# A change to a kernel

A Trainium2 kernel in raw Bass. Each change is traced through the code before it is run; then its result is given, and at the end why.

## The inputs

From the reference program:

~~~python
D_MODEL = 1024
BATCH = 1
SEQ = 512
DEPTH = 1
CHUNK = 64
Q_BLOCK = 128
MIX_WIDTH = D_MODEL
POOL_WIDTH = MIX_WIDTH // 2
POOL_WINDOWS = (2, 4, 8, 16)
POOL_GROUPS = len(POOL_WINDOWS)
POOL_GROUP_DIM = POOL_WIDTH // POOL_GROUPS
ATTN_WIDTH = MIX_WIDTH - POOL_WIDTH
DIFF_HEAD_DIM = 64
V_HEAD_DIM = 2 * DIFF_HEAD_DIM
N_DIFF_HEADS = ATTN_WIDTH // V_HEAD_DIM
IN_WIDTH = POOL_WIDTH + 3 * ATTN_WIDTH
D_FF = 2816
CONV_WIDTH = 3
ROPE_THETA = 10000.0
EPS = 1e-6
PLE_DIM = 256
ATT_HEADS = 8
ATT_HEAD_DIM = 64
KV_LATENT = 128
IDX_HEADS = 8
IDX_HEAD_DIM = 64
TOPK_MAX = 256
ATT_SCALE = ATT_HEAD_DIM ** -0.5
IDX_W_SCALE = (IDX_HEADS ** -0.5) * (IDX_HEAD_DIM ** -0.5)
REL_BUCKETS = 32
REL_MAX_DIST = 128
HG_HEADS = 4
HG_KEY_DIM = 128
HG_VAL_DIM = 128
ATT_WIDTH = ATT_HEADS * ATT_HEAD_DIM
IDX_Q_WIDTH = IDX_HEADS * IDX_HEAD_DIM
HG_KW = HG_HEADS * HG_KEY_DIM
HG_VW = HG_HEADS * HG_VAL_DIM
N_IN = sum(IN_SPLITS)
_drawn_inputs = setup_inputs
def setup_inputs(seed=0):
    out = dict(first_inputs(seed))
    for name, value in second_inputs(seed + 1).items():
        if name != "x":
            out[name + "_2"] = value
    return out
def setup_inputs(seed=0):
    import zlib
    import numpy as np
    out = dict(_drawn_inputs(seed))
    spreads = {}
    factors = {'lambda_k2': 6.949,
     'conv_b': 2.762,
     'rel_bias_2': 4.572,
     'kv_norm_g_2': 3.614,
     'kidx_norm_g_2': 3.128,
     'b_gate_2': 8.0,
     'ffn2_pre_g_2': 2.889,
     'ffn2_post_g_2': 4.305,
     'ple_pre_g_2': 18.262,
     'hgrn_lb_2': 3.087,
     'hgrn_norm_g_2': 4.877,
     'ple_post_g_2': 3.143}
    for name, (base, spread) in spreads.items():
        noise = np.random.default_rng([zlib.crc32(name.encode()), seed]).standard_normal(out[name].shape)
        drawn = base * np.exp(spread * noise) if base else spread * noise
        out[name] = __import__('jax').numpy.asarray(drawn.astype(out[name].dtype))
    for name, factor in factors.items():
        out[name] = (out[name] * factor).astype(out[name].dtype)
    return out
~~~

## The kernel

This version passes the check below. Parts that the changes do not touch are left out, as marked.

~~~python
from contextlib import ExitStack
import numpy as np
import concourse.bass as bass
from concourse import mybir
F32 = mybir.dt.float32
F32R = mybir.dt.float32r
BF16 = mybir.dt.bfloat16
I32 = mybir.dt.int32
ALU = mybir.AluOpType
ACT = mybir.ActivationFunctionType
AX_X = mybir.AxisListType.X
P = 128
T = 512
# ... lines 14 to 17 left out
QB = T // P
EPS = 1e-6
HEADS = 4
DSA_HEADS = 8
DIFF_SCALE = 64 ** -0.5
# ... lines 23 to 30 left out
LEVELS = (1, 2, 4, 8, 16, 32, 64, 128, 256)
DOWN_CHUNKS = FC // 2
SLOT = DOWN_CHUNKS * P
SLOTS = 4
# ... lines 35 to 72 left out
def spread(first_tile, end_tile, rates):
    steps, at, end = [], first_tile * DC, end_tile * DC
    for rate in rates:
        pieces, left = [], min(rate, end - at)
# ... lines 77 to 88 left out
HGRN_STEPS = HEADS * len(LEVELS)
# ... lines 90 to 94 left out
TILE = {}
# ... lines 96 to 123 left out
AUX = {}
def _aux(*name):
    AUX[name] = len(AUX)
# ... lines 127 to 202 left out
def constants():
# ... lines 204 to 213 left out
    for g, w in enumerate(WINDOWS):
        count[:, g, :] = (1.0 / np.minimum(np.arange(PAD) + 1, w)).astype(np.float32)
    tri = np.where(i[None, :] > i[:, None], np.float32(-1e38), np.float32(0)).astype(np.float32)
    masks = np.zeros((P, 8, P), np.int32)
    masks[:, 0, :] = np.eye(P, dtype=np.int32)
    for l in range(7):
        b = LEVELS[l]
        s, t = i[:, None], i[None, :]
        masks[:, l + 1, :] = (s // (2 * b) == t // (2 * b)) & (s % (2 * b) < b) & (t % (2 * b) >= b)
    resets = np.ones((P, 3, T), np.float32)
    for n, seg in enumerate((64, 128, 256)):
        resets[:, n, ::seg] = 0.0
    return {"c_ident": ident, "c_ones": np.ones((P, P), np.float32), "c_rot": rot, "c_onehot": onehot[:32],
            "c_count": count.reshape(P, -1), "c_tri": tri, "c_masks": masks.reshape(P, -1),
            "c_resets": resets.reshape(P, -1)}
# ... lines 229 to 236 stand in the diff
        base = (nc.sbuf_base + 31) // 32 * 32
        arena_bytes = (nc.sbuf_usable_end - base) // 32 * 32 - 64
        ctx.enter_context(nc.sbuf_tensor("arena", [P, arena_bytes // 4], F32))
        limit = base + arena_bytes
        def placer(start, end):
            at = [start]
# ... lines 243 to 268 left out
        chunk = keep("chunk", [P, 2, T])
# ... lines 270 to 354 left out
        masks = r3("masks", [P, 8, P], I32)
        resets = r3("resets", [P, 3, T])
        hq = r3("hq", [P, 2, T])
        hf = r3("hf", [P, 2, T])
        r3 = placer(after_scores, after_steps)
        hk = r3("hk", [P, 2, T])
        run = [r3("run0", [P, 3, T])]
# ... lines 362 to 364 left out
        diff = r3("diff", [P, 2, T])
        decay = r3("decay", [P, 2, T])
        qk = r3("qk", [P, 2, T])
        pair_d = r3("pair_d", [P, 2, T])
# ... lines 369 to 382 left out
        def aux_bank(*name):
            return bank[BANKS + AUX[name] % AUX_BANKS]
# ... lines 385 to 397 left out
        def aux_sem(*name):
            return aux_free[AUX[name] % AUX_BANKS]
        def aux_read(*name):
            return aux_sem(*name), AUX[name] // AUX_BANKS + 1
# ... lines 402 to 410 left out
        aux_ready = sem("aux_ready")
        aux_free = [sem(f"aux_free{i}") for i in range(AUX_BANKS)]
        head_ready = sem("head_ready")
# ... lines 414 to 462 left out
        k_ready = sem("k_ready")
        diff_ready = sem("diff_ready")
        decay_ready = sem("decay_ready")
        qk_ready = sem("qk_ready")
# ... lines 467 to 471 left out
        sums_ready = sem("sums_ready")
# ... lines 473 to 479 left out
        def _(sp):
            def load_unit(src, u, slot, size):
                sp.dma_start(raw[:, slot, 0:size], src).then_inc(raw_loaded[slot], 16)
            def load_stage(name):
                first, n, blocks = UNIT[name]
                src = ins["w_" + name]
# ... lines 486 to 498 left out
                if loops:
                    with sp.Fori(0, loops) as it:
                        for j in range(SLOTS):
                            u = first + straight + j
                            sp.wait_ge(unit_done, u - SLOTS + 1 + it * SLOTS)
                            unit = src[bass.ds(it * SLOTS + (straight + j), 1), :, :]
                            load_unit(unit.rearrange("u p m -> (u p) m"), u, u % SLOTS, size)
                for i in range(straight + loops * SLOTS, n):
                    u = first + i
                    sp.wait_ge(unit_done, u - SLOTS + 1)
                    load_unit(src[i], u, u % SLOTS, size)
# ... lines 510 to 524 left out
        def _(pool):
            def split_unit(u, size, it=0, per_loop=0):
                slot, half = u % SLOTS, u % SLOTS
                hi, lo, src = w_hi[:, half, 0:size], w_lo[:, half, 0:size], raw[:, slot, 0:size]
                pool.wait_ge(unit_high, u + 1 + it * per_loop)
                pool.tensor_tensor(lo, src, hi.bitcast(F32), ALU.subtract).then_inc(unit_split, 1)
# ... lines 531 to 533 left out
                if loops > 1:
                    with pool.Fori(0, loops) as it:
                        for j in range(SLOTS):
                            split_unit(first + start + j, size, it, SLOTS)
                    start += SLOTS * loops
                for i in range(start, end):
                    split_unit(first + i, size)
# ... lines 541 to 560 stand in the diff
            split_units("proj2", SLOTS, LEAD2 + 3)
            pool.wait_ge(const2_loaded, 16 * 3)
            pool.wait_ge(rstd_ready, STAT["kidx"] + 1)
            for a in range(DSA_STEPS + 4):
                if a < DSA_STEPS:
                    h, i = a // QB, a % QB
                    end, first_col = (i + 1) * P, (QB - 1 - i) * P
# ... lines 568 to 570 left out
                        pool.wait_ge(selected_ready, 3)
                    if a >= 2:
                        former = aux_read("logit", a - 2)
                        pool.wait_ge(former[0], former[1])
                    pool.tensor_tensor(bias_mask[a % 2][:, 0:end], t_bias[:, h % 2, first_col:first_col + end],
                                       score[i][:, :], ALU.add).then_inc(bias_mask_ready, 1)
# ... lines 577 to 586 stand in the diff
            def wait(pair):
                pe.wait_ge(pair[0], pair[1])
            def wait_bank(stage, i, turn=0):
                number, former = TILE[stage, i]
                if former:
                    pe.wait_ge(bank_free[number], former + turn)
            def unit_blocks(u, n, dst, chunk_at, hi, lo, first, last, it=0, per_loop=0, ready=None,
                            units=1):
                half = u % SLOTS
                pe.wait_ge(unit_split, u + 1 + it * per_loop)
                for c in range(n):
# ... lines 598 to 600 left out
                    wh, wl = w_hi[:, half, c * P:(c + 1) * P], w_lo[:, half, c * P:(c + 1) * P]
                    mm(dst[:, :], wh, hi[:, k, :], start=(first and c == 0), stop=False)
                    mm(dst[:, :], wh, lo[:, k, :], start=False, stop=False)
                    step = mm(dst[:, :], wl, hi[:, k, :], start=False, stop=(last and c == n - 1))
# ... lines 605 to 610 left out
            def fill(stage, pieces):
                for t, c0, c1 in pieces:
# ... lines 613 to 616 left out
                    for c in range(c0, c1):
                        cols = slice(c * P, (c + 1) * P)
                        wh, wl = w_hi[:, u % SLOTS, cols], w_lo[:, u % SLOTS, cols]
                        mm(dst[:, :], wh, a_hi[:, c, :], start=(c == 0), stop=False)
                        mm(dst[:, :], wh, a_lo[:, c, :], start=False, stop=False)
                        step = mm(dst[:, :], wl, a_hi[:, c, :], start=False, stop=(c == DC - 1))
# ... lines 623 to 668 left out
            def first_three(stage, split, hi=a_hi, lo=a_lo):
                first = UNIT[stage][0]
                def part(i, k):
                    if k == 0:
                        wait_bank(stage, i)
                        pe.wait_ge(unit_split, first + i + 1)
                    dst, cols = tile_bank(stage, i), slice(k * P, (k + 1) * P)
                    wh, wl = w_hi[:, (first + i) % SLOTS, cols], w_lo[:, (first + i) % SLOTS, cols]
                    mm(dst[:, :], wh, hi[:, k, :], start=(k == 0), stop=False)
                    mm(dst[:, :], wh, lo[:, k, :], start=False, stop=False)
                    step = mm(dst[:, :], wl, hi[:, k, :], start=False, stop=(k == DC - 1))
                    if k == DC - 1:
                        step.then_inc(unit_done, 1)
# ... lines 682 to 732 left out
            def down(stage, turn):
                first = UNIT[stage][0]
                with pe.Fori(0, DC // 4) as it:
                    for at, i in enumerate(DOWN_ORDER):
                        j, half = i // 2, i % 2
# ... lines 738 to 774 left out
            for a in range(ATT_STEPS + 2):
# ... lines 776 to 781 left out
                if a < ATT_STEPS:
# ... lines 783 to 786 left out
                    for n, dst in enumerate(scores):
                        rows = slice(64 * n, 64 * n + 64)
# ... lines 789 to 799 left out
                if 1 <= a <= ATT_STEPS:
# ... lines 801 to 805 left out
                    step.then_inc(aux_ready, 1)
                if a < 2:
                    dst = aux_wait("bias", a)
                    cols = slice(0, T) if a == 0 else slice(T, BIAS_COLS)
                    mm(dst[0:DSA_HEADS, 0:cols.stop - cols.start], rel[:, :], onehot[:, cols], start=True,
                       stop=True).then_inc(aux_ready, 1)
                if a in POOL_AT:
# ... lines 813 to 815 left out
                    mm(dst[:, :], pool_w[:, g, :], pool_d[:, g % 2, :], start=True, stop=True).then_inc(aux_ready, 1)
                if a >= 2:
                    b = a - 2
                    h, i = b // QB, b % QB
                    if i == 0:
                        wait_bank("attn", h)
                        wait(aux_read("vtok", h))
                    wait(aux_read("turn", b))
# ... lines 824 to 827 left out
                    if i == QB - 1:
                        step.then_inc(head_ready, 1)
# ... lines 830 to 853 left out
            for n in range(LEAD2):
# ... lines 855 to 858 left out
                for kind, m in AFTER2[n]:
# ... lines 860 to 865 left out
                    elif kind == "wturn":
# ... lines 867 to 871 left out
                        step.then_inc(aux_ready, 1)
                    elif kind == "ckvtok":
# ... lines 874 to 877 left out
                        step.then_inc(aux_ready, 1)
                    elif kind == "qlat":
                        dst = aux_wait(kind, m)
                        wait(tile_read("proj2", 7 + m // 2))
                        rows = slice(64 * (m % 2), 64 * (m % 2) + 64)
                        mm(dst[:, :], wuk[rows, m // 2, :], qa[rows, (m // 2) % 2, :], start=True,
                           stop=True).then_inc(aux_ready, 1)
                    elif kind == "vturn":
# ... lines 886 to 890 left out
                        step.then_inc(aux_ready, 1)
                    else:
# ... lines 893 to 896 left out
                        rows = slice(64 * (h % 2), 64 * (h % 2) + 64)
                        mm(dst[:, 0:(i + 1) * P], qidx[rows, h // 2, i * P:(i + 1) * P],
                           kidx[rows, 0:(i + 1) * P], start=True, stop=True).then_inc(aux_ready, 1)
            for a in range(DSA_STEPS + 4):
                if a < DSA_STEPS:
# ... lines 902 to 904 left out
                    wait(aux_read("qlat", h))
                    mm(dst[:, 0:end], qlat[:, h, i * P:end], ckv[:, 0:end], start=True,
                       stop=True).then_inc(aux_ready, 1)
                if 2 <= a < DSA_STEPS + 2:
# ... lines 909 to 914 left out
                    step.then_inc(aux_ready, 1)
                if a < DSA_STEPS + 3:
                    fill("proj2", FILL2[a])
                if 3 <= a < DSA_STEPS + 3:
                    b = a - 3
                    h, i = b // QB, b % QB
                    if i == 0:
                        wait_bank("olat", h)
                        wait(aux_read("ckvtok", 0))
                    wait(aux_read("turn2", b))
                    dst = tile_bank("olat", h)
                    for j in range(i + 1):
                        step = mm(dst[:, i * P:(i + 1) * P], ckv_tok[:, j, :],
                                  attn2_t[:, b % 2, j * P:(j + 1) * P], start=(j == 0), stop=(j == i))
                    if i == QB - 1:
                        step.then_inc(head_ready, 1)
                if a >= 11 and a % 8 == 3:
                    t = (a - 11) // 8
                    dst = aux_wait("ya", t)
                    wait(tile_read("olat", 2 * t))
                    wait(tile_read("olat", 2 * t + 1))
                    for n in range(2):
                        step = mm(dst[64 * n:64 * n + 64, :], wuv[:, 2 * t + n, :], olat[:, n, :], start=True,
                                  stop=True)
                    step.then_inc(aux_ready, 1)
# ... lines 940 to 946 stand in the diff
                dst = tile_bank("hgrn", h)
                for i in range(QB):
                    blocks = [(i, pair_d[:, s, i * P:(i + 1) * P])]
                    if i % 2:
                        blocks.append((i - 1, pair_1[:, s, i // 2, :]))
                    if i >= 2:
                        blocks += [(j, pair_2[:, s, j, (i - 2) * P:(i - 1) * P]) for j in range(2)]
                    for n, (j, pairs) in enumerate(blocks):
                        step = mm(dst[:, i * P:(i + 1) * P], v2[:, j, h, :], pairs, start=(n == 0),
                                  stop=(n == len(blocks) - 1))
                step.then_inc(head_ready, 1)
            for h in range(HEADS):
                s = h % 2
                dst = aux_wait("pair0", h)
                pe.wait_ge(k_ready, h + 1)
                for j in range(QB):
                    cols = slice(j * P, (j + 1) * P)
                    step = mm(dst[:, cols], hk[:, s, cols], hq[:, s, cols], start=True, stop=True)
                step.then_inc(aux_ready, 1)
# ... lines 966 to 981 stand in the diff
                        hgrn_out(h - 1)
                    if h and l == 8:
                        sum_head("hgrn", h - 1)
            hgrn_out(HEADS - 1)
            for i, units in [(0, 1), (2, 0), (1, 1), (3, 2)] + [(i, 1) for i in range(4, 2 * DC)]:
                first = UNIT["branch"][0]
# ... lines 988 to 991 left out
                if i == 0:
                    sum_head("hgrn", HEADS - 1)
                    aux_all_free(len(AUX))
# ... lines 995 to 1000 left out
            hidden("up3", "pre2", len(AUX))
            down("down3", 2)
            for i in range(DC):
# ... lines 1004 to 1012 left out
                for c in range(2):
                    cols = slice((2 * (i % 4) + c) * P, (2 * (i % 4) + c + 1) * P)
                    wh, wl = w_hi[:, u % SLOTS, cols], w_lo[:, u % SLOTS, cols]
                    mm(dst[:, :], wh, p_split[:, c, :], start=(c == 0), stop=False)
                    mm(dst[:, :], wh, p_split[:, 2 + c, :], start=False, stop=False)
                    step = mm(dst[:, :], wl, p_split[:, c, :], start=False, stop=(c == 1))
                step.then_inc(unit_done if i % 4 == 3 else head_ready, 1)
# ... lines 1020 to 1024 left out
        def _(act):
            fn = nc.scalar.activation
            def wait(pair):
                act.wait_ge(pair[0], pair[1])
            def unit_high_part(u, it=0, per_loop=0):
# ... lines 1030 to 1033 left out
                fn(w_hi[:, slot, 0:size], raw[:, slot, 0:size], ACT.Copy).then_inc(unit_high, 1)
# ... lines 1035 to 1052 left out
            def square(stage, k, src, made, scale=1.0):
# ... lines 1054 to 1057 left out
                fn(sq[:, q % 2, :], src, ACT.Square, scale=scale).then_inc(sq_ready, 1)
            def take_root(name, width, columns=QB):
                act.wait_ge(total_ready, SUM[name] + 1)
                fn(root[:, 0:columns], stat_bank[:, 0:columns], ACT.Sqrt, bias=prm("eps"), scale=1.0 / width).then_inc(
# ... lines 1062 to 1064 left out
            def square_head(group, h, src):
                if h >= 2:
                    act.wait_ge(head_summed, h - 1 + (3 if group == "hgrn" else 0))
                fn(sq[:, h % 2, :], src[:, h, :], ACT.Square).then_inc(head_sq, 1)
            def high(c, dst):
                act.wait_ge(chunk_ready, c + 1)
                fn(dst, chunk[:, c % 2, :], ACT.Copy).then_inc(hi_ready, 1)
            def scaled_high(g, k):
                fn(a_hi[:, k, :], x[:, k, :], ACT.Copy, scale=prm(g, k)).then_inc(hi_ready, 1)
# ... lines 1074 to 1086 left out
            def keep_branch(stage, square_stage):
                for k in range(DC):
# ... lines 1089 to 1093 left out
                    fn(y[:, k, :], tile_bank(stage, k)[:, :], ACT.Copy).then_inc(tile_sem(stage, k), 1)
            for dst, name in ((rot[:, :], "c_rot"), (pool_w[:, :, :], "pool_w"), (count[:, :, :], "c_count"),
                              (onehot[:, :], "c_onehot"), (rel[:, :], "rel")):
                src = ins[name].rearrange("p (g c) -> p g c", g=4) if name == "c_count" else ins[name]
                act.dma_start(dst, src).then_inc(const1_loaded, 16)
# ... lines 1099 to 1134 left out
            for a in range(ATT_STEPS + 2):
                if a < ATT_STEPS:
# ... lines 1137 to 1142 left out
                    for n in range(2):
                        act.wait_ge(neg_max, 2 * a + n + 1)
                        s = 2 * (a % 2) + n
                        fn(prob[:, a % 2, n, 0:end], aux_bank("score", a, n)[:, 0:end], ACT.Exp,
                           bias=small[:, 8 + s:9 + s], scale=DIFF_SCALE,
# ... lines 1148 to 1162 left out
                       ACT.Copy).then_inc(aux_sem("bias", a), 1)
# ... lines 1164 to 1197 left out
            def silu_pairs(i, it=0, per_loop=0):
                first = UNIT["up1"][0]
                for j in (i, i + 1):
# ... lines 1201 to 1207 left out
                    to = h_hi[:, bass.ds(it * per_loop + j, 1), :].rearrange("p k t -> p (k t)")
# ... lines 1209 to 1256 left out
            def load_bias(h):
                src = bias_rows[h]
# ... lines 1259 to 1261 left out
            act.wait_ge(bias_out, 16 * DSA_HEADS)
# ... lines 1263 to 1267 left out
            def keep_gate(n):
# ... lines 1269 to 1271 left out
                fn(spill_slot[s % 2][:, :], tile_bank("proj2", n)[:, :], ACT.Copy).then_inc(tile_sem("proj2", n), 1)
                wait(tile_read("proj2", n))
                act.dma_start(spill[s], spill_slot[s % 2][:, :]).then_inc(spill_out[s % 2], 16)
            for n, name in enumerate(TILES2[:LEAD2]):
# ... lines 1276 to 1291 left out
                for ev, m in AFTER2[n]:
# ... lines 1293 to 1298 left out
                    act.wait_ge(aux_ready, AUX[ev, m] + 1)
                    if ev == "ckvtok":
                        fn(ckv_tok[:, :, :], small_out.rearrange("p (j d) -> p j d", j=QB), ACT.Copy).then_inc(
                            aux_sem(ev, m), 1)
                    elif ev == "qlat":
                        fn(qlat[:, m, :], small_out, ACT.Copy, scale=ATT_SCALE).then_inc(aux_sem(ev, m), 1)
                    elif ev == "vturn":
                        fn(v2[:, :, m, :], small_out.rearrange("p (j d) -> p j d", j=QB), ACT.Copy).then_inc(
                            aux_sem(ev, m), 1)
                    else:
# ... lines 1309 to 1311 left out
                        fn(relu[:, m % 2, 0:w], small_out[:, 0:w], ACT.Relu).then_inc(aux_sem(ev, m), 1)
            def load_query(h):
                act.dma_start(hq[:, h % 2, :], spill[h]).then_inc(hq_loaded[h % 2], 16)
            def load_forget(h):
                act.dma_start(hf[:, h % 2, :], spill[8 + h]).then_inc(hf_loaded[h % 2], 16)
            def log_forget(h):
                act.wait_ge(f_ready, h + 1)
                if h >= 2:
                    act.wait_ge(sums_ready, h - 1)
                fn(logf[h % 2][:, :], hf[:, h % 2, :], ACT.Ln).then_inc(logf_ready, 1)
            for a in range(DSA_STEPS + 4):
                if 2 <= a < DSA_STEPS + 2:
                    b = a - 2
                    act.wait_ge(aux_ready, AUX["turn2", b] + 1)
                    n = (b % QB + 1) * P
                    fn(attn2_t[:, b % 2, 0:n], aux_bank("turn2", b)[:, 0:n], ACT.Copy).then_inc(
                        aux_sem("turn2", b), 1)
                if a < DSA_STEPS:
# ... lines 1330 to 1334 left out
                    fn(prob2[:, a % 2, 0:end], logit[:, a % 2, 0:end], ACT.Exp,
                       bias=small[:, 24 + a % 2:25 + a % 2],
# ... lines 1337 to 1343 left out
                if 3 <= a < DSA_STEPS + 3 and (a - 3) % QB == QB - 1:
                    h = (a - 3) // QB
                    act.wait_ge(head_ready, HEADS + h + 1)
                    if h >= 2:
                        act.wait_ge(aux_ready, AUX["ya", (h - 2) // 2] + 1)
                    fn(olat[:, h % 2, :], tile_bank("olat", h)[:, :], ACT.Copy).then_inc(tile_sem("olat", h), 1)
                if a == 4:
                    act.dma_start(resets[:, :, :], ins["c_resets"].rearrange("p (l t) -> p l t", l=3)).then_inc(
                        const3_loaded, 16)
                    act.dma_start(masks[:, :, :], ins["c_masks"].rearrange("p (l t) -> p l t", l=8)).then_inc(
# ... lines 1354 to 1362 left out
            act.wait_ge(aux_ready, AUX["ya", 3] + 1)
            for h in range(HEADS):
                act.dma_start(hg[:, h, :], spill[4 + h]).then_inc(hg_loaded, 16)
            def keep_head(h):
                act.wait_ge(head_ready, HEADS + DSA_HEADS + h + 1)
                fn(oh[:, h, :], tile_bank("hgrn", h)[:, :], ACT.Copy).then_inc(tile_sem("hgrn", h), 1)
                wait(tile_read("hgrn", h))
                square_head("hgrn", h, oh)
            def keep_far_pairs(h, m):
                if h >= 2:
                    act.wait_ge(head_ready, HEADS + DSA_HEADS + h - 1)
                act.wait_ge(aux_ready, AUX["pair", h, m] + 1)
                src = aux_bank("pair", h, m)
                if m == 7:
                    fn(pair_1[:, h % 2, :, :], src[:, 0:2 * P].rearrange("p (n t) -> p n t", n=2),
                       ACT.Copy).then_inc(aux_sem("pair", h, m), 1)
# ... lines 1379 to 1398 stand in the diff
                        for t in closed(FILL2[GAP2 + e - 3]):
                            keep_gate(t)
                    if 1 <= h < HEADS - 1 and l == 2:
                        load_query(h + 1)
                    if h == 0 and l in (2, 7):
                        act.wait_ge(k_ready, 1 + (l == 7))
# ... lines 1405 to 1413 left out
            for pieces in FILL2[GAP2 + HGRN_STEPS - 3:]:
                for t in closed(pieces):
# ... lines 1416 to 1421 left out
            act.wait_ge(aux_ready, len(AUX))
# ... lines 1423 to 1425 left out
            for t in range(4):
                act.wait_ge(chunk_ready, SPLIT["y"] + t + 1)
                fn(a_hi[:, t, :], ya[:, t, :], ACT.Copy).then_inc(hi_ready, 1)
# ... lines 1429 to 1432 left out
            def open_gates(m):
                act.wait_ge(gates_scaled, m + 1)
                for n in range(2):
                    slot = gates_in[:, 2 * (m % 2) + n, :]
                    fn(slot, slot, ACT.Sigmoid, bias=prm("b_gate", 8 * n + m)).then_inc(gates_open, 1)
# ... lines 1438 to 1457 left out
            def keep_pproj(i):
                if i % 4 == 3:
                    units_done(UNIT["pproj"][0] + i // 4 + 1)
                else:
                    act.wait_ge(head_ready, 2 * HEADS + DSA_HEADS + i - i // 4 + 1)
                fn(p_proj[:, i, :], tile_bank("pproj", i)[:, :], ACT.Copy).then_inc(tile_sem("pproj", i), 1)
# ... lines 1464 to 1493 left out
        def _(dve):
            v = nc.vector
            steps = [0]
            def step(ins_, it=0, per_loop=0):
                steps[0] += 1
                ins_.then_inc(dve_step, 1)
                dve.wait_ge(dve_step, steps[0] + (it * per_loop if per_loop else 0))
            def wait(pair):
                dve.wait_ge(pair[0], pair[1])
# ... lines 1503 to 1529 left out
            def low(c, dst, hi):
                dve.wait_ge(hi_ready, c + 1)
                v.tensor_tensor(dst, chunk[:, c % 2, :], hi.bitcast(F32), ALU.subtract).then_inc(act_ready, 1)
# ... lines 1533 to 1694 left out
            def pool_difference(t):
# ... lines 1696 to 1699 left out
                src, shift, n = pool_in[:, g % 2, :], 1, 0
                while shift < w:
                    to = pool_s[:, n % 2, :]
                    step(v.tensor_tensor(to[:, PAD:], src[:, PAD:], src[:, PAD - shift:PAD + T - shift], ALU.add))
                    src, shift, n = to, 2 * shift, n + 1
# ... lines 1705 to 1834 left out
            def hiddens(stage, turn):
                first = UNIT[stage][0]
                slots = [gate, silu]
                def pairs(at, it=0, skip=0, finish=()):
                    u0 = first + 4 * at
                    for j in range(2):
# ... lines 1841 to 1856 left out
                        v.tensor_tensor(hidden_at(h_lo, it, 2 * at + j), val[:, :],
                                        hidden_at(h_hi, it, 2 * at + j).bitcast(F32), ALU.subtract).then_inc(
# ... lines 1859 to 1889 left out
            def take_tile2(n):
# ... lines 1891 to 1898 left out
                elif kind == "qa":
                    if t >= 2:
                        dve.wait_ge(aux_ready, AUX["qlat", 2 * t - 3] + 1)
                    dst = qa[:, t % 2, :]
                elif kind == "i":
                    if t >= 2:
                        dve.wait_ge(aux_ready, AUX["vturn", t - 2] + 1)
# ... lines 1906 to 1911 left out
            def norm_keys(name):
                n, src, dst, g = {"ckv": (0, ckv_raw, ckv, "kv_norm_g"),
# ... lines 1914 to 1916 left out
                v.scalar_tensor_tensor(dst[:, :], src[:, :], prm(g), rstd[:, :], ALU.mult, ALU.mult).then_inc(
# ... lines 1918 to 1926 left out
            def index_step(s):
                i, h = IDX_STEPS[s]
                w = (i + 1) * P
                wait(aux_read("idx", s))
# ... lines 1931 to 1933 left out
                else:
                    v.scalar_tensor_tensor(score[i][:, :], relu[:, s % 2, 0:w], widx[:, i, h:h + 1],
                                           score[i][:, :], ALU.mult, ALU.add).then_inc(relu_used, 1)
                dve.wait_ge(relu_used, s + 1)
                if h == DSA_HEADS - 1:
                    step(v.tensor_tensor(score[i][:, i * P:], score[i][:, i * P:], tri[:, :], ALU.add))
                if i < QB - 1:
                    for _r in range(2):
                        top8(i + 1)
                    if h == DSA_HEADS - 1:
                        selected(i + 1)
            dve.wait_ge(const2_loaded, 16 * 3)
            for n in range(TILES2.index("gate0")):
                take_tile2(n)
                for ev, m in AFTER2[n]:
                    if ev == "spread":
                        norm_keys(m)
                    elif ev == "wturn":
                        dve.wait_ge(aux_ready, AUX["wturn", 0] + 1)
                        v.tensor_scalar(widx[:, :, :],
                                        aux_bank("wturn", 0)[:, 0:32].rearrange("p (j h) -> p j h", j=QB),
                                        IDX_W_SCALE, None, ALU.mult).then_inc(aux_sem("wturn", 0), 1)
                        wait(aux_read("wturn", 0))
                    elif ev == "idx":
# ... lines 1958 to 1962 left out
            step(v.tensor_scalar(small[:, 40:44], small[:, 36:40], -1.0, 1.0, ALU.mult, ALU.add))
            def make_forget(h):
                s = h % 2
                dve.wait_ge(hf_loaded[s], 16 * (h // 2 + 1))
                v.tensor_scalar(hf[:, s, :], hf[:, s, :], small[:, 40 + h:41 + h], small[:, 36 + h:37 + h],
                                ALU.mult, ALU.add).then_inc(f_ready, 1)
                dve.wait_ge(f_ready, h + 1)
# ... lines 1970 to 1976 stand in the diff
                dve.wait_ge(logf_ready, h + 1)
                sum_ = v.tensor_tensor_scan(run[h % 2][:, n, :], resets[:, n, :], logf[h % 2][:, :], 0.0, ALU.mult,
                                            ALU.add)
                if n == 2:
                    sum_.then_inc(sums_ready, 1)
            for a in range(DSA_STEPS + 4):
                if a < DSA_STEPS:
# ... lines 1984 to 1986 left out
                    dve.wait_ge(aux_ready, AUX["logit", a] + 1)
                    if a >= 2:
                        dve.wait_ge(exp2_done, a - 1)
                    v.tensor_tensor(logit[:, s, 0:end], aux_bank("logit", a)[:, 0:end], bias_mask[s][:, 0:end],
                                    ALU.add).then_inc(aux_sem("logit", a), 1)
# ... lines 1992 to 1995 left out
                if a < DSA_STEPS:
                    wait(aux_read("logit", a))
# ... lines 1998 to 2000 left out
                if 1 <= a <= DSA_STEPS:
                    b = a - 1
                    end, s = (b % QB + 1) * P, b % 2
                    if b >= 2:
                        dve.wait_ge(aux_ready, AUX["turn2", b - 2] + 1)
# ... lines 2006 to 2010 left out
                if a == DSA_STEPS:
# ... lines 2012 to 2014 left out
                    step(v.memset(pair_d[:, :, :], 0.0))
                if a == DSA_STEPS + 2:
                    for n in range(3):
                        make_sum(0, n)
                if a >= 11 and a % 8 == 3:
                    t = (a - 11) // 8
                    dve.wait_ge(aux_ready, AUX["ya", t] + 1)
# ... lines 2022 to 2044 stand in the diff
                size = BLOCKS_OF[u] * P
                dve.wait_ge(unit_high, u + 1)
                dve.wait_ge(unit_split, u)
                v.tensor_tensor(w_lo[:, u % SLOTS, 0:size], raw[:, u % SLOTS, 0:size],
                                w_hi[:, u % SLOTS, 0:size].bitcast(F32), ALU.subtract).then_inc(unit_split, 1)
# ... lines 2050 to 2062 stand in the diff
                    if h == 1 and l in (1, 2):
                        make_forget(1 + l)
                    if l == 4 and h + 1 < HEADS:
                        make_keys(h + 1)
                    if 5 <= l < 8 and h + 1 < HEADS:
                        make_sum(h + 1, l - 5)
            for pieces in FILL2[GAP2 + HGRN_STEPS - 4:]:
                for t in closed(pieces):
                    split_for(t)
            for t in range(4):
                dve.wait_ge(hi_ready, SPLIT["y"] + t + 1)
                v.tensor_tensor(a_lo[:, t, :], ya[:, t, :], a_hi[:, t, :].bitcast(F32), ALU.subtract).then_inc(
# ... lines 2075 to 2089 left out
            for m in range(DC):
# ... lines 2091 to 2101 left out
                v.tensor_tensor(chunk[:, c % 2, :], gated[:, 0, :], gated[:, 1, :], ALU.add).then_inc(
# ... lines 2103 to 2113 left out
            for c in range(2):
# ... lines 2115 to 2117 left out
                v.tensor_copy(chunk[:, n % 2, :], pe_in[:, c, :]).then_inc(chunk_ready, 1)
# ... lines 2119 to 2153 left out
    at = {}
# ... lines 2155 to 2157 left out
        at[name] = pos
# ... lines 2159 to 2214 left out
def kernel(**inputs):
# ... lines 2216 to 2219 left out
    ins = {name: nc.dram_tensor(f"in_{name}", a.shape, mybir.dt.from_np(a.dtype), kind="ExternalInput").ap()
           for name, a in arrays.items()}
    spill = nc.dram_tensor("spill", (28, P, T), F32, kind="Internal").ap()
    bias_rows = nc.dram_tensor("bias_rows", (DSA_HEADS, P, BIAS_COLS), F32, kind="Internal").ap()
# ... lines 2224 to 2227 left out
~~~

## The check

Each version is built for the chip and then run in the instruction-level simulator with its race detector on. The run must end, and the outputs must be finite and agree with the reference within bounds. A version can fail by a data race, a semaphore race, a deadlock, NaN or inf, wrong values, a read of memory that it has not written, or a refusal by the build. The simulator fills memory that was never written with NaN and refuses most reads of bytes that still belong to an earlier tile. The race detector takes semaphore waits and drains, with what follows from them, as order. Queue order serves between TensorE's matmuls and transposes, except in the row-tile case below; on another engine it does not order a compute instruction's write after an earlier compute instruction's read, whatever the distance. It also counts as data races, when nothing orders them, two engines on one PSUM bank and 32-partition quadrant, reads included; two matmuls from different row tiles of one tiling mode into one bank and quadrant; and two Pool instructions in which different Q7 cores both read or both write the same 16 partitions, the cores being counted from each operand's start partition. A wait on an engine's compute instruction covers its earlier compute instructions. Most reads of SBUF or PSUM bytes last written under another tensor's name are refused, padding included.

## Change 1, to the kernel above

~~~diff
--- before.py
+++ after.py
@@ -229,8 +229,15 @@
 ROUND = 12582912.0
 PI_BELOW = 3.1415925
 TURN_PARTS = (6.28125, 8117 / 2 ** 22, float(2 * np.pi - 6.28125 - 8117 / 2 ** 22))
-def decays(h, l):
-    return 12 * h + (l + 1 if l < 6 else 6 + 2 * (l - 5))
+NEAR = len(LEVELS) - 3
+def products(h, l):
+    return (len(LEVELS) - 1) * h + l
+def level_of(n):
+    return n // (len(LEVELS) - 1), n % (len(LEVELS) - 1) + 1
+def differences(h, l):
+    return (NEAR - 1) * h + l
+def difference_of(n):
+    return n // (NEAR - 1), n % (NEAR - 1) + 1
 LAST_UNIT = sum(n for _, n, _ in STAGES)
 def two_blocks(nc, ins, spill, bias_rows, out):
     with ExitStack() as ctx:
@@ -541,20 +548,18 @@
             def split_for(t):
                 u = UNIT["proj2"][0] + t + 3
                 split_unit(u, BLOCKS_OF[u] * P)
-            def make_diff(e):
-                h, l = e // len(LEVELS), e % len(LEVELS)
+            def make_diff(n):
+                h, l = difference_of(n)
                 b = LEVELS[l]
-                if l == 0:
+                if l == 1:
                     pool.wait_ge(sums_ready, h + 1)
-                if e >= 2:
-                    pool.wait_ge(decay_ready, decays((e - 2) // len(LEVELS), (e - 2) % len(LEVELS)))
-                src = run[h % 2][:, max(0, l - 6), :].rearrange("p (n c) -> p n c", c=2 * b)
-                to = diff[:, e % 2, :].rearrange("p (n c) -> p n c", c=2 * b)
+                if n >= 2:
+                    pool.wait_ge(decay_ready, products(*difference_of(n - 2)))
+                src = run[h % 2][:, 0, :].rearrange("p (n c) -> p n c", c=2 * b)
+                to = diff[:, n % 2, :].rearrange("p (n c) -> p n c", c=2 * b)
                 mid = src[:, :, b - 1:b].broadcast_to([P, T // (2 * b), b])
-                ins_ = pool.tensor_tensor(to[:, :, 0:b], mid, src[:, :, 0:b], ALU.subtract)
-                if b <= 32:
-                    ins_ = pool.tensor_tensor(to[:, :, b:2 * b], src[:, :, b:2 * b], mid, ALU.subtract)
-                ins_.then_inc(diff_ready, 1)
+                pool.tensor_tensor(to[:, :, 0:b], mid, src[:, :, 0:b], ALU.subtract)
+                pool.tensor_tensor(to[:, :, b:2 * b], src[:, :, b:2 * b], mid, ALU.subtract).then_inc(diff_ready, 1)
             split_units("proj1", 0, UNIT["proj1"][1])
             split_units("wo", 0, SLOTS)
             pool.wait_ge(unit_split, UNIT["proj2"][0] + SLOTS)
@@ -577,10 +582,8 @@
                 if a >= 3:
                     for t in closed(FILL2[a - 3]):
                         split_for(t)
-            make_diff(0)
-            for e in range(HGRN_STEPS):
-                if e + 1 < HGRN_STEPS:
-                    make_diff(e + 1)
+            for n in range(HEADS * (NEAR - 1)):
+                make_diff(n)
         @block.tensor
         def _(pe):
             mm = nc.tensor.matmul
@@ -940,7 +943,7 @@
             fill("proj2", FILL2[GAP2])
             def hgrn_out(h):
                 wait_bank("hgrn", h)
-                for l in (6, 7, 8):
+                for l in range(4, len(LEVELS)):
                     wait(aux_read("pair", h, l))
                 wait(aux_read("vturn", h))
                 s = h % 2
@@ -966,16 +969,26 @@
                 for l, b in enumerate(LEVELS):
                     e = h * len(LEVELS) + l
                     dst = aux_wait("pair", h, l)
-                    pe.wait_ge(qk_ready, e + 1)
-                    if b <= 64:
-                        pieces = [(j, j * P, P, j * P) for j in range(QB)]
-                    elif b == 128:
-                        pieces = [(0, P, P, 0), (2, 3 * P, P, P)]
+                    if l:
+                        pe.wait_ge(qk_ready, products(h, l))
+                    pairs = qk[:, products(h, l) % 2, :]
+                    if l == 0:
+                        for j in range(QB):
+                            half = slice(j * P // 2, (j + 1) * P // 2)
+                            step = mm(dst[:, half], hk[:, s, j * P:(j + 1) * P], chunk[:, s, half], start=True,
+                                      stop=True)
+                    elif b <= 64:
+                        for j in range(QB):
+                            block_ = pairs[:, j * P:(j + 1) * P]
+                            to = dst[:, j * P // 2:(j + 1) * P // 2].rearrange("p (n c) -> p n c", c=b)
+                            step = mm(to, block_, block_.rearrange("p (n c) -> p n c", c=2 * b)[:, :, b:2 * b],
+                                      start=True, stop=True)
                     else:
-                        pieces = [(0, 2 * P, 2 * P, 0), (1, 2 * P, 2 * P, 2 * P)]
-                    for j, q0, n, col in pieces:
-                        step = mm(dst[:, col:col + n], qk[:, e % 2, j * P:(j + 1) * P], qk[:, e % 2, q0:q0 + n],
-                                  start=True, stop=True)
+                        pieces = ([(0, P, P, 0), (2, 3 * P, P, P)] if b == 128 else
+                                  [(0, 2 * P, 2 * P, 0), (1, 2 * P, 2 * P, 2 * P)])
+                        for j, q0, n, col in pieces:
+                            step = mm(dst[:, col:col + n], pairs[:, j * P:(j + 1) * P], pairs[:, q0:q0 + n],
+                                      start=True, stop=True)
                     step.then_inc(aux_ready, 1)
                     fill("proj2", FILL2[GAP2 + 1 + e])
                     if h and l == 2:
@@ -1379,20 +1392,40 @@
                 else:
                     fn(pair_2[:, h % 2, :, :], src[:, :].rearrange("p (n t) -> p n t", n=2),
                        ACT.Copy).then_inc(aux_sem("pair", h, m), 1)
+            def keep_near_pairs(h, l):
+                b = LEVELS[l]
+                if h >= 2:
+                    act.wait_ge(head_ready, HEADS + DSA_HEADS + h - 1)
+                act.wait_ge(aux_ready, AUX["pair", h, l] + 1)
+                wait(aux_read("pair", h, 4))
+                src = aux_bank("pair", h, l)[:, 0:T // 2].rearrange("p (j n c) -> p j n c", j=QB, c=b)
+                dst = pair_d[:, h % 2, :].rearrange("p (j n c) -> p j n c", j=QB, c=2 * b)
+                for n in range(P // (2 * b)):
+                    rows = slice(2 * b * n, 2 * b * n + b)
+                    kept = fn(dst[rows, :, n, b:2 * b], src[rows, :, n, :], ACT.Copy)
+                kept.then_inc(aux_sem("pair", h, l), 1)
+            def make_decay(h, l):
+                b, n = LEVELS[l], products(h, l)
+                if n > 2:
+                    act.wait_ge(qk_ready, n - 2)
+                if l < NEAR:
+                    act.wait_ge(diff_ready, differences(h, l))
+                    fn(decay[:, n % 2, :], diff[:, (differences(h, l) - 1) % 2, :], ACT.Exp).then_inc(decay_ready, 1)
+                    return
+                act.wait_ge(sums_ready, h + 1)
+                src = run[h % 2][:, l - NEAR, :].rearrange("p (n c) -> p n c", c=2 * b)
+                to = decay[:, n % 2, :].rearrange("p (n c) -> p n c", c=2 * b)
+                for m in range(T // (2 * b)):
+                    fn(to[:, m, 0:b], src[:, m, 0:b], ACT.Exp, bias=src[:, m, b - 1:b], scale=-1.0)
+                fn(to[:, :, b:2 * b], src[:, :, b:2 * b], ACT.Exp).then_inc(decay_ready, 1)
             for h in range(HEADS):
-                for l, b in enumerate(LEVELS):
+                for l in range(len(LEVELS)):
                     e = h * len(LEVELS) + l
-                    act.wait_ge(diff_ready, e + 1)
-                    if e >= 2:
-                        act.wait_ge(qk_ready, e - 1)
-                    if b <= 32:
-                        fn(decay[:, e % 2, :], diff[:, e % 2, :], ACT.Exp).then_inc(decay_ready, 1)
-                    else:
-                        split_ap = lambda ap: ap.rearrange("p (n c) -> p n c", c=2 * b)
-                        to = split_ap(decay[:, e % 2, :])
-                        fn(to[:, :, 0:b], split_ap(diff[:, e % 2, :])[:, :, 0:b], ACT.Exp).then_inc(decay_ready, 1)
-                        fn(to[:, :, b:2 * b], split_ap(run[h % 2][:, l - 6, :])[:, :, b:2 * b],
-                           ACT.Exp).then_inc(decay_ready, 1)
+                    if l:
+                        make_decay(h, l)
+                    if l == len(LEVELS) - 1:
+                        keep_near_pairs(h, 5)
+                        keep_near_pairs(h, 6)
                     if h and l in (0, 1):
                         keep_far_pairs(h - 1, 7 + l)
                     if e >= 3:
@@ -1970,7 +2003,10 @@
             def make_keys(h):
                 s = h % 2
                 dve.wait_ge(hq_loaded[s], 16 * (h // 2 + 1))
-                v.tensor_scalar(hk[:, s, :], hf[:, s, :], -1.0, 1.0, ALU.mult, ALU.add).then_inc(k_ready, 1)
+                v.tensor_scalar(hk[:, s, :], hf[:, s, :], -1.0, 1.0, ALU.mult, ALU.add)
+                odd = lambda ap: ap.rearrange("p (n c) -> p n c", c=2)[:, :, 1]
+                v.tensor_tensor(chunk[:, s, 0:T // 2], odd(hq[:, s, :]), odd(hf[:, s, :]), ALU.mult).then_inc(
+                    k_ready, 1)
                 dve.wait_ge(k_ready, h + 1)
             def make_sum(h, n):
                 dve.wait_ge(const3_loaded, 32)
@@ -2022,23 +2058,32 @@
                     step(v.tensor_copy(ya[:, t, :], aux_bank("ya", t)[:, :]))
                     dve.sem_inc(aux_sem("ya", t), 1)
                     dve.sem_inc(chunk_ready, 1)
-            def make_qk(e):
-                h, l = e // len(LEVELS), e % len(LEVELS)
-                s, b = h % 2, LEVELS[l]
+            def make_qk(h, l):
+                s, b, n = h % 2, LEVELS[l], products(h, l)
                 part = lambda ap: ap.rearrange("p (n c) -> p n c", c=2 * b)
-                dve.wait_ge(decay_ready, decays(h, l))
-                if e >= 2:
-                    dve.wait_ge(aux_ready, AUX["pair", (e - 2) // 9, (e - 2) % 9] + 1)
-                to, d = part(qk[:, e % 2, :]), part(decay[:, e % 2, :])
+                dve.wait_ge(decay_ready, n)
+                if n > 2:
+                    former, at = level_of(n - 3)
+                    dve.wait_ge(aux_ready, AUX["pair", former, at] + 1)
+                to, d = part(qk[:, n % 2, :]), part(decay[:, n % 2, :])
                 v.tensor_tensor(to[:, :, 0:b], part(hk[:, s, :])[:, :, 0:b], d[:, :, 0:b], ALU.mult)
                 v.tensor_tensor(to[:, :, b:2 * b], part(hq[:, s, :])[:, :, b:2 * b], d[:, :, b:2 * b],
                                 ALU.mult).then_inc(qk_ready, 1)
-            def keep_pairs(name, h, level):
+            def keep_own(h):
+                name = ("pair0", h)
                 dve.wait_ge(aux_ready, AUX[name] + 1)
                 view = lambda ap: ap.rearrange("p (n t) -> p n t", n=QB)
-                mask = masks[:, level:level + 1, :]
-                v.copy_predicated(view(pair_d[:, h % 2, :]), mask.broadcast_to([P, QB, P]),
+                v.copy_predicated(view(pair_d[:, h % 2, :]), masks[:, 0:1, :].broadcast_to([P, QB, P]),
                                   view(aux_bank(*name)[:, :])).then_inc(aux_sem(*name), 1)
+                wait(aux_read(*name))
+            def keep_pairs(h, l):
+                name, b = ("pair", h, l), LEVELS[l]
+                dve.wait_ge(aux_ready, AUX[name] + 1)
+                halves = lambda ap, j: ap.rearrange("p (j n c) -> p j n c", j=j, c=2 * b)[:, :, :, b:2 * b]
+                mask = halves(masks[:, l + 1, :], 1).broadcast_to([P, QB, P // (2 * b), b])
+                v.copy_predicated(halves(pair_d[:, h % 2, :], QB), mask,
+                                  aux_bank(*name)[:, 0:T // 2].rearrange("p (j n c) -> p j n c", j=QB, c=b)).then_inc(
+                    aux_sem(*name), 1)
                 wait(aux_read(*name))
             def split_for(t):
                 u = UNIT["proj2"][0] + t + 3
@@ -2050,13 +2095,14 @@
             for h in range(HEADS):
                 for l in range(len(LEVELS)):
                     e = h * len(LEVELS) + l
-                    make_qk(e)
+                    if l:
+                        make_qk(h, l)
                     if l == 1:
                         if h >= 2:
                             dve.wait_ge(head_ready, HEADS + DSA_HEADS + h - 1)
-                        keep_pairs(("pair0", h), h, 0)
-                    if l >= 2:
-                        keep_pairs(("pair", h, l - 2), h, l - 1)
+                        keep_own(h)
+                    if 2 <= l < NEAR + 1:
+                        keep_pairs(h, l - 2)
                     if e >= 2:
                         for t in closed(FILL2[GAP2 + e - 4]):
                             split_for(t)
~~~

### Trace

Step 1. The hunks in order.
- Helpers: `decays` goes; `NEAR` = 6, `products` = 8h+l, `level_of`, `differences` = 5h+l and `difference_of` come.
- Pool: `make_diff` covers levels 1 to 5 only, in 20 calls; touches `diff`, `run`, `diff_ready`, `decay_ready`.
- PE: `hgrn_out` waits on pair levels 4 to 8. Level 0 multiplies `hk` by `chunk`; levels 1 to 6 write 256 packed columns of the aux bank.
- ACT: `keep_near_pairs` writes `pair_d` for levels 5 and 6; `make_decay` makes levels 6 to 8 from `run` directly.
- DVE: `make_keys` also writes `chunk[:, s, 0:256]`; `make_qk` skips level 0; `keep_own` and `keep_pairs` use packed banks, levels 0 to 4.

Step 2. Diff counts. `make_diff(n)`: n=0 is (0,1), slot 0. n=4 is (0,5). n=5 is (1,1), waits `sums_ready` 2 and `decay_ready` products(0,4)=4, the last reader of slot 1 (n=3). n=19 is (3,5), waits products(3,3)=27. ACT waits `diff_ready` at `differences(h, l)` = n+1 and reads slot `(differences(h, l) - 1) % 2` = n%2. These agree. Both Pool instructions start at partition 0, so no core crossing arises, and the increment is on the second.

Step 3. Decay and qk counts. Each product increments `decay_ready` once and `qk_ready` once. n=1 and n=2 use fresh slots. n=3 on ACT waits `qk_ready` 1, the reader of slot 1. On DVE n=3 waits level_of(0)=(0,1). n=9 is (1,1): level_of(6)=(0,7), product 7, same slot. n=32 waits level_of(29)=(3,6), product 30. PE reads `products(h, l) % 2` after `qk_ready` 8h+l. Consistent.

Step 4. Does `run` survive long enough now that ACT reads it? `make_sum(h + 1, l - 5)` at head h, l=5 overwrites the slot of head h-1. Its readers are Pool (levels 1 to 5) and ACT (6 to 8). DVE has waited `decay_ready` 8h+5, past product 8h of (h-1,8), and ACT waited for Pool's diffs. The fresh read is guarded by `act.wait_ge(sums_ready, h + 1)`, the increment being on scan n=2.

Step 5. Are the direct exponentials right? Level 6, b=64, uses `run[..., 0]` with resets every 64: the first half is exp(mid - run[s]), the second exp(run[t]), counted from the reset at b. Levels 7 and 8 use resets 128 and 256, equal to b. Loop trips are 4, 2, 1. The bias is a [128,1] fp32 SBUF operand, which the skill page "ScalarE: Activation LUTs" allows beside scale -1.

Step 6. Level 0. The pair is s even, t=s+1, decay f_t alone. `chunk` column m holds q·f of time 2m+1; block j takes columns 64j to 64j+63, exactly its odd times. `hk` is 1-f. The same number as before, short of rounding. `hf` holds f after `make_forget`, and `log_forget` writes `logf`, not `hf`. Could the next load overwrite `hf` or `hq`? `k_ready` now sits on the second instruction, so waiters on it cover both reads. For `load_query(h + 1)` at l=2, ACT waited `qk_ready` 8h, which is qk(h-1,8), the last DVE reader of that slot; PE's pair0(h-1) had finished long before.

Step 7. `chunk` ownership. It is a `keep` tensor, and its name has its own bytes. Earlier readers among the printed lines: ACT `high`, which `low` waits for through `hi_ready`, and DVE `low` itself, whose `act_ready` feeds the matmuls that DVE later waits on through `aux_ready`. Within the phase, `make_keys(h+1)` overwrites the slot read by pair(h-1,0), and DVE has waited for that pair in `keep_pairs`. Only columns 0:256 are read, all written. The `chunk_ready` increments for `ya` carry data in `ya`, not `chunk`. The later gated writes follow all of these waits on DVE.

Step 8. Packed matmuls. For b=2, `to` is [P,32,2] and the moving operand [P,32,2]; for b=64, [P,1,64] each. Output per block is 64 columns at 64j, within one bank. Each matmul has start and stop, so clearing written-bits of the bank harms no open group. Rows in the k half hold k·q products; others are masked or not copied.

Step 9. Unpacking. `keep_pairs` l=0: destination [P,4,64,1], mask [P,4,64,1] with step 0 on j, source [P,4,64,1]. l=4: [P,4,4,16]. Three free dimensions each, one tensor from PSUM. Mask columns b:2b are precisely those where mask l+1 can be 1. ACT level 5: rows 0:32 and 64:96, columns 32:64 and 96:128 of each block; level 6: rows 0:64, columns 64:128. Start partitions are 0 and 64, source and destination alike. The rest of the lower triangle stays zero from the memset. These match the old masks.

Step 10. Are ACT's `pair_d` writes ordered? Before: `wait(aux_read("pair", h, 4))` covers DVE's own, level 0 to 4 copies and the memset. For h≥2, `head_ready` covers PE's read for h-2. After: `hgrn_out` waits levels 4 (DVE), 5 and 6 (ACT). DVE's next write to the slot, `keep_own(h+2)`, waits `head_ready`. Levels 5 and 6 are disjoint. The `aux_free` increments from two engines on one bank are serialized by PE's `aux_wait` before reuse.

Step 11. Can delayed freeing deadlock? AUX_BANKS is not printed. With 3 banks, pair(h,8) needs (h,5), freed at ACT l=8 after `make_decay(h,8)`, which needs qk(h,6), itself needing pair(h,4). `keep_near_pairs(h, 6)` needs pair(h,6), whose bank was freed by `keep_pairs(h,3)`. With 2, pair(h,7) needs (h,5), reached the same way. With 4, pair0(h+1) needs (h,5). Then (h,7) and (h,8) are freed at the next head's l=0 and 1; decay(h+1,1) needs only qk(h,7). No cycle.

Step 12. One tighter coupling: at l=8 ACT waits for pair(h,6) before `keep_gate` for `FILL2[GAP2 + e - 3]`, so PE must pass fills up to `GAP2 + e - 2`. That locks if such a fill needs a tile bank which that very `keep_gate` frees. `TILE`, BANKS and the fill rates are left out. A tile takes eight chunks, and several tile banks would make the lag harmless; the printed lines show no cycle.

Step 13. Weighing. Counts, slots, values and orders all close. The riskiest new access is ACT's partial write into `pair_d`, closed by `wait(aux_read("pair", h, 4))` on one side and `for l in range(4, len(LEVELS))` on the other. Remaining doubt lies in the unprinted tile schedule and unseen uses of the renumbered semaphores. The forecast is that the version will pass.

Verdict before the run: it passes the check (chance of passing: 82 in 100).

### Result

The version passed the check. It also gave the right result on a Trainium2 chip.

## Why change 1 passed

A near version failed with a data race:

~~~text
RaceCondition: Single-core race (core 0)
WRITE(pair_d_138) without proper synchronization with prior op WRITE(pair_d_138) which is DVE instruction #1173, but this WRITE is only synchronized with DVE instructions through #1172.
Prior Instruction I-11109 : DVE CopyPredicated wait:S[aux_ready]>=178 out=[dt.float32@pair_d_138_set+16:[[1024, 128], [32, 16], [1, 16]]] in=[dt.int32@masks_127_set+656:[[1024, 128], [0, 4], [32, 4], [1, 16]], dt.float32@bank4_set:[[512, 128], [1, 256]]]  update:S[aux_free0]++1
[cut]
~~~

From that version to this one:

~~~diff
--- before.py
+++ after.py
@@ -1398,4 +1398,5 @@
                     act.wait_ge(head_ready, HEADS + DSA_HEADS + h - 1)
                 act.wait_ge(aux_ready, AUX["pair", h, l] + 1)
+                wait(aux_read("pair", h, 4))
                 src = aux_bank("pair", h, l)[:, 0:T // 2].rearrange("p (j n c) -> p j n c", j=QB, c=b)
                 dst = pair_d[:, h % 2, :].rearrange("p (j n c) -> p j n c", j=QB, c=2 * b)
~~~

The weak point is `pair_d`, now filled by two engines. DVE writes it in `keep_own` and `keep_pairs` for levels 0 to 4; ACT writes it in `keep_near_pairs` for levels 5 and 6. The line that keeps this ordered is `wait(aux_read("pair", h, 4))`, the only line that differs in the near version.

The message fits. Its prior write is a CopyPredicated with mask offset 656 = 5·128 + 16, width 16 and 256 packed PSUM columns: `keep_pairs(h, 4)`, in slot 0. The later write is likely ACT's level 5 copy, whose columns 32:64 meet the level 4 pattern at 48:64. The printed pattern counts whole, although the mask is zero for those rows.

Without the line, ACT at l = 8 has waited in `make_decay(h, 8)` for `qk_ready` 8h+6. DVE issues `make_qk(h, 6)` and then `keep_pairs(h, 4)`, so that wait stops one instruction short: likely #1172 against #1173. `aux_ready` is raised by PE and says nothing of DVE's copy. With the line, ACT waits for the `aux_free` increment on that copy, and a wait covers the engine's earlier instructions, by the stated check. On the other side, `for l in range(4, len(LEVELS))` makes PE wait for both writers.

The trace in hindsight. Step 10 decided it: it named the line that the near version lacks and the writes it covers.

Two statements are false. Step 1 says that `keep_own` and `keep_pairs` both use packed banks. Only `keep_pairs` does: `keep_own` reads the whole pair0 bank, `view(aux_bank(*name)[:, :])`, in blocks of 128 columns, as the unchanged pair0 matmuls write it. The verdict does not rest on this. Step 11: "decay(h+1,1) needs only qk(h,7)". `make_decay` at level 1 also waits `diff_ready` for `differences(h + 1, 1)` = 5h+6. That difference needs `sums_ready` h+2, which DVE supplies at l = 7 of head h, and `decay_ready` 8h+4; neither needs the banks of (h,7) or (h,8), so no cycle follows.

Step 11 guessed at AUX_BANKS and step 12 at the tile schedule, both left out; step 7 leaned partly on unprinted uses of `chunk`. The passing run settles these doubts for the simulator, and the separate chip run gave the right result.

To carry over. When part of a buffer's writes moves to another engine, find the wait that covers the first engine's last write to that buffer, counted in its issue order; a neighbouring semaphore can stop one instruction short, and a mask does not shrink the pattern the race detector compares.
